# A change to a kernel

A Trainium2 kernel in raw Bass for eight cores. Each change is traced through the code before it is run; then its result is given, and at the end why.

## The inputs

From the reference program:

~~~python
D_MODEL = 1024
BATCH = 2
SEQ = 8192
DEPTH = 1
PLE_DIM = 256
D_MIX = D_MODEL
RET_HEADS = 4
RET_HEAD_DIM = 128
RET_WIDTH = RET_HEADS * RET_HEAD_DIM
RET_CHUNK = 128
MLA_HEADS = 8
MLA_NOPE_DIM = 64
MLA_ROPE_DIM = 32
MLA_QK_DIM = MLA_NOPE_DIM + MLA_ROPE_DIM
MLA_V_DIM = 64
MLA_Q_LORA = 384
MLA_KV_LORA = 256
Q_BLOCK = 128
IN_COLS = 4 * RET_WIDTH + MLA_Q_LORA + MLA_KV_LORA + MLA_ROPE_DIM
D_FF = ((8 * D_MODEL // 3 + 255) // 256) * 256
ROPE_BASE = 10000.0
EPS = 1e-6
def setup_inputs(seed: int = 0) -> dict:
    key = jax.random.key(seed)
    ks = jax.random.split(key, 24)
    L = DEPTH
    def nrm(k, shape, fan_in):
        return jax.random.normal(k, shape, jnp.float32) * (fan_in ** -0.5)
    def gain(k, shape):
        return 1.0 + 0.05 * jax.random.normal(k, shape, jnp.float32)
    return {
        "x": jax.random.normal(ks[0], (BATCH, SEQ, D_MODEL), jnp.float32),
        "p": jax.random.normal(ks[1], (DEPTH, BATCH, SEQ, PLE_DIM), jnp.float32),
        "positions": jnp.broadcast_to(jnp.arange(SEQ, dtype=jnp.int32)[None], (BATCH, SEQ)),
        "pre_mix_norm": gain(ks[2], (L, D_MODEL)),
        "w_in": nrm(ks[3], (L, D_MODEL, IN_COLS), D_MODEL),
        "ret_gn_w": gain(ks[4], (L, RET_WIDTH)),
        "mla_q_norm": gain(ks[5], (L, MLA_Q_LORA)),
        "w_uq": nrm(ks[6], (L, MLA_Q_LORA, MLA_HEADS * MLA_QK_DIM), MLA_Q_LORA),
        "mla_kv_norm": gain(ks[7], (L, MLA_KV_LORA)),
        "w_ukv": nrm(ks[8], (L, MLA_KV_LORA, MLA_HEADS * (MLA_NOPE_DIM + MLA_V_DIM)), MLA_KV_LORA),
        "w_o": nrm(ks[9], (L, D_MIX, D_MODEL), D_MIX),
        "post_mix_norm": gain(ks[10], (L, D_MODEL)),
        "pre_ffn_norm": gain(ks[11], (L, D_MODEL)),
        "w_gate": nrm(ks[12], (L, D_MODEL, D_FF), D_MODEL),
        "w_up": nrm(ks[13], (L, D_MODEL, D_FF), D_MODEL),
        "w_down": nrm(ks[14], (L, D_FF, D_MODEL), D_FF),
        "post_ffn_norm": gain(ks[15], (L, D_MODEL)),
        "w_ple_proj": nrm(ks[16], (L, PLE_DIM, D_MODEL), PLE_DIM),
        "ple_norm": gain(ks[17], (L, D_MODEL)),
        "w_ple_gate": nrm(ks[18], (L, D_MODEL, D_MODEL), D_MODEL),
        "b_ple_gate": 0.02 * jax.random.normal(ks[19], (L, D_MODEL), jnp.float32),
    }
~~~

## The kernel

This version passes the check below. Parts that the changes do not touch are left out, as marked.

~~~python
import contextlib
import math
import numpy as np
import concourse.bass as bass
import concourse.mybir as mybir
from concourse.bass_utils import run_bass_kernel_spmd
F32 = mybir.dt.float32
BF16 = mybir.dt.bfloat16
I32 = mybir.dt.int32
AF = mybir.ActivationFunctionType
ALU = mybir.AluOpType
D = 1024
S = 8192
NBLK = 64
NG = 8
NCH = 16
NOWN = 16
INC = 2720
DFF = 2816
NFC = 22
EPS = 1e-6
PI = math.pi
RET_LOGG = [math.log(1.0 - 2.0 ** (-5.0 - h)) for h in range(4)]
SM_SCALE = 1.0 / math.sqrt(96.0)
ACOLS = 53184
class Arena:
    def __init__(self, tile, ncols):
        self.t = tile
        self.n = ncols
        self.top = 0
    def f32(self, cols):
        off = self.top
        self.top += cols
        assert self.top <= self.n, ("arena overflow", self.top, self.n)
        return self.t[:, off:off + cols]
    def bf(self, cols):
        return self.f32((cols + 1) // 2).bitcast(BF16)[:, 0:cols]
    def i32(self, cols):
        return self.f32(cols).bitcast(I32)
class Chain:
    def __init__(self, e, sem, start=0):
        self.e = e
        self.sem = sem
        self.n = start
    def mark(self, ins):
        ins.then_inc(self.sem, 1)
        self.n += 1
    def settle(self):
        self.e.wait_ge(self.sem, self.n)
def build_program():
    nc = bass.Bass("TRN2", target_bir_lowering=False)
    def din(name, shape, dt=F32):
        return nc.dram_tensor(name, shape, dt, kind="ExternalInput").ap()
    x_all = din("x_all", [S, D])
    x_turned = din("x_turned", [NCH, 128, 8, 512])
    p_own = din("p_own", [NOWN * 128, 256])
    pos_all = din("pos_all", [128, NBLK], I32)
    chunk_end = din("chunk_end", [128, 8])
    before = din("before", [128, 8])
    amask = din("amask", [128, 8 * 256])
    rope_inv = din("rope_inv", [128, 80])
    pre_mix_norm = din("pre_mix_norm", [D])
    w_in = din("w_in", [D, INC])
    ret_gn_w = din("ret_gn_w", [512])
    mla_q_norm = din("mla_q_norm", [384])
    w_uq = din("w_uq", [384, 768])
    mla_kv_norm = din("mla_kv_norm", [256])
    w_ukv = din("w_ukv", [256, 1024])
    w_o = din("w_o", [D, D])
    post_mix_norm = din("post_mix_norm", [D])
    pre_ffn_norm = din("pre_ffn_norm", [D])
    w_gate = din("w_gate", [D, DFF])
    w_up = din("w_up", [D, DFF])
    w_down = din("w_down", [DFF, D])
    post_ffn_norm = din("post_ffn_norm", [D])
    w_ple_proj = din("w_ple_proj", [256, D])
    ple_norm = din("ple_norm", [D])
    w_ple_gate = din("w_ple_gate", [D, D])
    b_ple_gate = din("b_ple_gate", [D])
    out = nc.dram_tensor("out", [NOWN * 128, D], F32, kind="ExternalOutput").ap()
    hs = nc.dram_tensor("hs", [NOWN * 128, D], F32, kind="Internal").ap()
    hnd = nc.dram_tensor("hnd", [NOWN * 128, D], BF16, kind="Internal").ap()
    end = nc.dram_tensor("end", [NOWN * 128, D], F32, kind="Internal").ap()
    es = contextlib.ExitStack()
    def sem(name):
        return es.enter_context(nc.semaphore(name))
    A = Arena(es.enter_context(nc.sbuf_tensor("arena", [128, ACOLS], F32))[:, :], ACOLS)
    PS = es.enter_context(nc.psum_tensor("ps", [128, 4096], F32))[:, :]
    banks = [PS[:, i * 512:(i + 1) * 512] for i in range(8)]
    pairs = [PS[:, i * 1024:(i + 1) * 1024] for i in range(4)]
    cv = Chain(None, sem("v_self"))
    ca = Chain(None, sem("a_self"))
    cg = Chain(None, sem("g_self"))
    ident = A.bf(128)
    identf = A.f32(128)
    cmask = A.bf(128)
    ones_t = A.f32(128)
    epsc = A.f32(1)
    gam = A.f32(512)
    inv_m = A.f32(16)
    stat = A.f32(64)
    junk = A.bf(1024)
    pos_own_f = A.f32(NOWN)
    m_carry = A.top
    ckvnT = A.bf(2 * S)
    cqnT = A.bf(3 * 2048)
    KT_A = A.bf(S)
    retT = A.bf(4 * 2048)
    m_ph12 = A.top
    ck3 = ckvnT.rearrange("p (k t) -> p k t", k=2)
    cq3 = cqnT.rearrange("p (k t) -> p k t", k=3)
    rt3 = retT.rearrange("p (k t) -> p k t", k=4)
    w_in_sb = A.bf(8 * INC)
    w_in3 = w_in_sb.rearrange("p (k n) -> p k n", k=8)
    pmn = A.f32(8)
    XT = [A.bf(4096).rearrange("p (k t) -> p k t", k=8) for _ in range(2)]
    XS = [A.f32(1024) for _ in range(2)]
    KT1 = [A.f32(512) for _ in range(2)]
    KT2 = [A.f32(512) for _ in range(2)]
    QT1 = A.f32(512)
    QT2 = A.f32(512)
    KB = [A.bf(512) for _ in range(4)]
    VE0 = [A.bf(512) for _ in range(2)]
    VE = [None] + [A.bf(512) for _ in range(3)]
    VM = [None] + [A.bf(512) for _ in range(3)]
    qb = A.bf(512)
    qkT = A.bf(1024)
    PT = A.bf(512)
    yn = A.f32(512)
    SGT = [A.f32(512) for _ in range(2)]
    ro = A.bf(512)
    CS = [A.f32(640) for _ in range(2)]
    TA, TB = QT1[:, 0:320], QT2[:, 0:320]
    TC_, TD = A.f32(320), A.f32(320)
    TI = TC_.bitcast(I32)
    pos_i = A.i32(NBLK)
    pos_f = A.f32(NBLK)
    inv80 = A.f32(80)
    che = A.f32(8)
    bef = A.f32(8)
    dk = A.f32(32)
    gg = A.f32(8)
    xss = A.f32(NBLK)
    xv = A.f32(NBLK)
    xr2 = A.f32(NBLK)
    xsd = A.f32(NBLK)
    xr = A.f32(NBLK)
    xep = A.f32(NBLK)
    css = A.f32(NBLK)
    csd = A.f32(NBLK)
    crc = A.f32(NBLK)
    qst = A.f32(3 * NCH)
    dkr = [A.f32(16) for _ in range(2)]
    geps = [A.f32(4) for _ in range(2)]
    gnst = A.f32(48)
    Rst = A.f32(512)
    Tt = A.f32(512)
    Rsel = A.bf(512)
    ckvn = [A.bf(1024) for _ in range(2)]
    krs = [A.f32(128) for _ in range(2)]
    kr1 = A.f32(128)
    kr2 = A.f32(128)
    krst = A.bf(4 * 96)
    cqn = A.bf(384)
    ckv_f32 = ckvnT.bitcast(F32)
    stg0 = [ckv_f32[:, i * INC:(i + 1) * INC] for i in range(3)]
    w_in_src = w_in.rearrange("(k p) n -> p k n", p=128)
    dk4 = dk.rearrange("p (a s h) -> p a s h", a=2, s=4)
    gg3 = gg.rearrange("p (a h) -> p a h", a=2)
    che3 = che.rearrange("p (a s) -> p a s", a=2)
    krst3 = krst.rearrange("p (s d) -> p s d", s=4)
    def trig_args(e, mark, settle, posf, nb, half, inv, T):
        n = nb * half
        Aa, Bb, Cc, Dd = [t[:, 0:n] for t in T]
        Bi = Bb.bitcast(I32)
        a3 = Aa.rearrange("p (b j) -> p b j", b=nb)
        mark(e.tensor_tensor(out=a3, in0=posf.unsqueeze(2).to_broadcast([128, nb, half]),
                             in1=inv.unsqueeze(1).to_broadcast([128, nb, half]), op=ALU.mult))
        settle()
        mark(e.tensor_scalar(out=Bi, in0=Aa, scalar1=1.0 / (2 * PI), scalar2=None, op0=ALU.mult))
        settle()
        mark(e.tensor_copy(out=Cc, in_=Bi))
        settle()
        mark(e.scalar_tensor_tensor(out=Aa, in0=Cc, scalar=-2 * PI, in1=Aa, op0=ALU.mult, op1=ALU.add))
        settle()
        mark(e.tensor_scalar(out=Bb, in0=Aa, scalar1=PI, scalar2=-2 * PI, op0=ALU.is_gt, op1=ALU.mult))
        mark(e.tensor_scalar(out=Dd, in0=Aa, scalar1=PI / 2, scalar2=None, op0=ALU.add))
        settle()
        mark(e.tensor_tensor(out=Cc, in0=Aa, in1=Bb, op=ALU.add))
        settle()
        mark(e.tensor_scalar(out=Cc, in0=Cc, scalar1=-PI, scalar2=PI, op0=ALU.max, op1=ALU.min))
        mark(e.tensor_scalar(out=Bb, in0=Dd, scalar1=PI, scalar2=-2 * PI, op0=ALU.is_gt, op1=ALU.mult))
        settle()
        mark(e.tensor_tensor(out=Dd, in0=Dd, in1=Bb, op=ALU.add))
        settle()
        return e.tensor_scalar(out=Dd, in0=Dd, scalar1=-PI, scalar2=PI, op0=ALU.max, op1=ALU.min)
    def trig(e, nb, half, T, Cf, Sf):
        n = nb * half
        C3 = Cf.rearrange("p (b j) -> p b j", b=nb)
        S3 = Sf.rearrange("p (b j) -> p b j", b=nb)
        c3 = T[3][:, 0:n].rearrange("p (b j) -> p b j", b=nb)
        s3 = T[2][:, 0:n].rearrange("p (b j) -> p b j", b=nb)
        e.activation(out=C3[:, :, 0:half], in_=c3, func=AF.Sin)
        e.activation(out=C3[:, :, half:2 * half], in_=c3, func=AF.Sin)
        e.activation(out=S3[:, :, 0:half], in_=s3, func=AF.Sin, scale=-1.0)
        return e.activation(out=S3[:, :, half:2 * half], in_=s3, func=AF.Sin)
    NB = NBLK
    d_misc, d_pos = sem("d_misc"), sem("d_pos")
    d_w0 = [sem("d_w0_%d" % i) for i in range(3)]
    d_xT = [sem("d_xT%d" % i) for i in range(2)]
    d_x = [sem("d_x%d" % i) for i in range(2)]
    g_const, a_const, v_const, a_w, v_w, v_pos = sem("g_const"), sem("a_const"), sem("v_const"), sem("a_w"), sem("v_w"), sem("v_pos")
    g_trig, a_trig, a_sx, v_st, a_sd, v_xr = sem("g_trig"), sem("a_trig"), sem("a_sx"), sem("v_st"), sem("a_sd"), sem("v_xr")
    p_rk, p_rv, p_ck, p_rq, p_rg, p_cq = sem("p_rk"), sem("p_rv"), sem("p_ck"), sem("p_rq"), sem("p_rg"), sem("p_cq")
    v_rk, v_ve, v_vm, v_ck, v_rq, v_cqn, v_pt = (sem("v_rk"), sem("v_ve"), sem("v_vm"), sem("v_ck"), sem("v_rq"),
                                                 sem("v_cqn"), sem("v_pt"))
    a_rc, a_rcq, a_sg, a_tc, a_tk, a_qk, a_gn, a_cq, a_ro = (sem("a_rc"), sem("a_rcq"), sem("a_sg"), sem("a_tc"), sem("a_tk"),
                                                             sem("a_qk"), sem("a_gn"), sem("a_cq"), sem("a_ro"))
    g_kb, g_qb, g_kr, g_T, g_ro, v_R = sem("g_kb"), sem("g_qb"), sem("g_kr"), sem("g_T"), sem("g_ro"), sem("v_R")
    p_u, p_tc, p_tk, p_y, p_tq, p_s, p_tcq, p_tro = (sem("p_u"), sem("p_tc"), sem("p_tk"), sem("p_y"), sem("p_tq"), sem("p_s"),
                                                     sem("p_tcq"), sem("p_tro"))
    v_gn, v_yn = sem("v_gn"), sem("v_yn")
    def ve_of(n):
        return VE0[(n // 4) % 2] if n % 4 == 0 else VE[n % 4]
    def sp_stage1(e):
        e.dma_start(out=inv80, in_=rope_inv).then_inc(d_misc, 16)
        e.dma_start(out=inv_m, in_=rope_inv[:, 64:80]).then_inc(d_misc, 16)
        e.dma_start(out=pmn, in_=pre_mix_norm.rearrange("(k p) -> p k", p=128), allow_slow_non_contiguous=True).then_inc(d_misc, 16)
        e.dma_start(out=che, in_=chunk_end).then_inc(d_misc, 16)
        e.dma_start(out=bef, in_=before).then_inc(d_misc, 16)
        e.dma_start(out=pos_i, in_=pos_all).then_inc(d_pos, 16)
        for k in range(8):
            if k >= 3:
                j = k - 3
                e.wait_ge(a_w if j % 2 == 0 else v_w, j // 2 + 1)
            e.dma_start(out=stg0[k % 3], in_=w_in_src[:, k, :]).then_inc(d_w0[k % 3], 16)
            if k < 2:
                e.dma_start(out=XS[k], in_=x_all[k * 128:(k + 1) * 128, :]).then_inc(d_x[k], 16)
        for n in range(2, NB):
            e.wait_ge(a_sx, n - 1)
            e.dma_start(out=XS[n % 2], in_=x_all[n * 128:(n + 1) * 128, :]).then_inc(d_x[n % 2], 16)
    def pe_stage1(e):
        e.wait_ge(g_const, 1)
        def proj(n, c0, ncols, bank):
            xt = XT[(n // 4) % 2]
            t = slice((n % 4) * 128, (n % 4 + 1) * 128)
            for kc in range(8):
                ins = e.matmul(bank[:, 0:ncols], lhsT=xt[:, kc, t], rhs=w_in3[:, kc, c0:c0 + ncols], start=(kc == 0), stop=(kc == 7))
            return ins
        def project(n):
            c, s = n // 4, n % 4
            if s == 0:
                e.wait_ge(d_xT[c % 2], 16 * (c // 2 + 1))
            if s == 0:
# ... lines 255 to 324 left out
        def retained(c):
            e.wait_ge(a_tk, c + 1)
            e.wait_ge(v_pt, c + 1)
            e.wait_ge(v_R, c + 1)
            for h in range(4):
                hs_ = slice(h * 128, (h + 1) * 128)
                e.matmul(banks[7][:, hs_], lhsT=PT[:, hs_], rhs=VE0[c % 2][:, hs_], start=True, stop=False)
                ins = e.matmul(banks[7][:, hs_], lhsT=qkT[:, hs_], rhs=Rsel[:, hs_], start=False, stop=True)
            ins.then_inc(p_y, 1)
        def turn_qk(c):
            t6 = banks[6].bitcast(BF16)
            if c >= 1:
                e.wait_ge(a_tc, c)
            e.wait_ge(g_qb, c + 1)
            e.wait_ge(g_kb, 4 * c + 1)
            for h in range(4):
                e.transpose(out=t6[:, h * 128:(h + 1) * 128], in_=qb[:, h * 128:(h + 1) * 128], identity=ident)
            for h in range(4):
                ins = e.transpose(out=t6[:, 512 + h * 128:512 + (h + 1) * 128], in_=KB[0][:, h * 128:(h + 1) * 128], identity=ident)
            ins.then_inc(p_tq, 1)
        def inner(c):
            e.wait_ge(v_ck, 4 * c + 2)
            e.wait_ge(a_qk, c + 1)
            for h in range(4):
                hs_ = slice(h * 128, (h + 1) * 128)
                ins = e.matmul(banks[0][:, hs_], lhsT=qkT[:, 512 + h * 128:512 + (h + 1) * 128], rhs=qkT[:, hs_], start=True, stop=True)
            ins.then_inc(p_s, 1)
        def turn_cq(c):
            t6 = banks[6].bitcast(BF16)
            e.wait_ge(a_qk, c + 1)
            e.wait_ge(v_cqn, c + 1)
            for k in range(3):
                ins = e.transpose(out=t6[:, k * 128:(k + 1) * 128], in_=cqn[:, k * 128:(k + 1) * 128], identity=ident)
            ins.then_inc(p_tcq, 1)
        def turn_out(c):
            t6 = banks[6].bitcast(BF16)
            e.wait_ge(a_cq, min(c + 2, NCH))
            e.wait_ge(g_ro, c + 1)
            for h in range(4):
                ins = e.transpose(out=t6[:, h * 128:(h + 1) * 128], in_=ro[:, h * 128:(h + 1) * 128], identity=ident)
            ins.then_inc(p_tro, 1)
# ... lines 366 to 383 left out
        update(NB - 1)
        turn_latent(NCH - 1)
        retained(NCH - 1)
        e.wait_ge(a_tc, NCH)
        turn_out(NCH - 1)
    def act_stage1(e):
        ca.e = e
# ... lines 391 to 396 left out
        def squares(n):
            e.wait_ge(d_x[n % 2], 16 * (n // 2 + 1))
            e.activation(out=XS[n % 2], in_=XS[n % 2], func=AF.Square, accum_out=xss[:, n:n + 1]).then_inc(a_sx, 1)
        def tables(c):
            t = CS[c % 2]
            e.wait_ge(g_trig, c + 1)
            if c >= 2:
                e.wait_ge(v_rk, 4 * c - 4)
                e.wait_ge(v_rq, c - 1)
                e.wait_ge(g_kr, c - 1)
            e.activation(out=t[:, 0:320], in_=TD, func=AF.Sin, scale=-2 * PI)
            e.activation(out=t[:, 320:640], in_=TC_, func=AF.Sin, scale=-2 * PI).then_inc(a_trig, 1)
        def deviation(c):
            e.wait_ge(v_st, c + 1)
            e.activation(out=xsd[:, 4 * c:4 * c + 4], in_=xv[:, 4 * c:4 * c + 4], func=AF.Sqrt).then_inc(a_sd, 1)
# ... lines 412 to 420 left out
        for n in range(NB):
# ... lines 422 to 428 left out
            ca.mark(e.activation(out=junk[:, 0:256], in_=bank[:, 0:256], func=AF.Square, accum_out=css[:, n:n + 1]))
            ca.settle()
            e.activation(out=csd[:, n:n + 1], in_=css[:, n:n + 1], func=AF.Sqrt, bias=xep[:, n:n + 1], scale=1.0 / 256).then_inc(a_rc, 1)
            if s == 0:
                e.wait_ge(p_cq, c + 1)
                ca.mark(e.activation(out=junk[:, 0:384], in_=banks[1][:, 0:384], func=AF.Square, accum_out=qst[:, 3 * c:3 * c + 1]))
                ca.settle()
                e.activation(out=qst[:, 3 * c + 1:3 * c + 2], in_=qst[:, 3 * c:3 * c + 1], func=AF.Sqrt, bias=xep[:, n:n + 1], scale=1.0 / 384).then_inc(a_rcq, 1)
                e.wait_ge(v_xr, c + 1)
                if c >= 2:
                    e.wait_ge(g_ro, c - 1)
                e.activation(out=SGT[c % 2], in_=banks[0], func=AF.Silu, scale=xr[:, n:n + 1]).then_inc(a_sg, 1)
                if c + 1 < NCH:
                    tables(c + 1)
                if c >= 1:
                    e.wait_ge(p_tc, c)
                    e.copy(out=ck3[:, :, (c - 1) * 512:c * 512], in_=banks[6].bitcast(BF16).rearrange("p (k t) -> p k t", k=2)).then_inc(a_tc, 1)
                    e.wait_ge(p_tk, c)
                    e.copy(out=KT_A[64:96, (c - 1) * 512:c * 512], in_=banks[7].bitcast(BF16)[64:96, 0:512]).then_inc(a_tk, 1)
            if n + 6 < NB:
                squares(n + 6)
            if s == 1:
                e.wait_ge(p_tq, c + 1)
                e.copy(out=qkT, in_=banks[6].bitcast(BF16)).then_inc(a_qk, 1)
            if s == 2:
                if c + 1 < NCH:
                    deviation(c + 1)
                e.wait_ge(p_tcq, c + 1)
                e.copy(out=cq3[:, :, c * 128:(c + 1) * 128], in_=banks[6].bitcast(BF16)[:, 0:384].rearrange("p (k t) -> p k t", k=3)).then_inc(a_cq, 1)
            if s == 3 and c >= 1:
                e.wait_ge(p_tro, c)
                e.copy(out=rt3[:, :, (c - 1) * 128:c * 128], in_=banks[6].bitcast(BF16)[:, 0:512].rearrange("p (k t) -> p k t", k=4)).then_inc(a_ro, 1)
        c = NCH
        e.wait_ge(p_tc, c)
        e.copy(out=ck3[:, :, (c - 1) * 512:c * 512], in_=banks[6].bitcast(BF16).rearrange("p (k t) -> p k t", k=2)).then_inc(a_tc, 1)
        e.wait_ge(p_tk, c)
        e.copy(out=KT_A[64:96, (c - 1) * 512:c * 512], in_=banks[7].bitcast(BF16)[64:96, 0:512]).then_inc(a_tk, 1)
        e.wait_ge(v_gn, c)
        e.activation(out=gnst[:, 36:40], in_=gnst[:, 32:36], func=AF.Sqrt).then_inc(a_gn, 1)
        e.wait_ge(p_tro, c)
        e.copy(out=rt3[:, :, (c - 1) * 128:c * 128], in_=banks[6].bitcast(BF16)[:, 0:512].rearrange("p (k t) -> p k t", k=4)).then_inc(a_ro, 1)
    def dve_stage1(e):
        cv.e = e
        e.wait_ge(d_pos, 16)
        e.wait_ge(d_misc, 80)
        cv.mark(e.tensor_copy(out=pos_f, in_=pos_i))
        cv.mark(e.tensor_scalar(out=inv80, in0=inv80, scalar1=1.0 / (2 * PI), scalar2=None, op0=ALU.mult))
        cv.settle()
        e.tensor_copy(out=pos_own_f, in_=pos_f.rearrange("p (c s) -> p c s", s=4)[:, :, 0]).then_inc(v_pos, 1)
        e.wait_ge(a_const, 1)
        e.tensor_scalar(out=dk, in0=dk, scalar1=128.0 ** -0.5, scalar2=None, op0=ALU.mult)
        e.tensor_scalar(out=gg, in0=gg, scalar1=EPS, scalar2=None, op0=ALU.mult).then_inc(v_const, 1)
        def row_stats(c):
            q = slice(4 * c, 4 * c + 4)
            a = c % 2
            e.wait_ge(a_sx, 4 * c + 4)
            e.wait_ge(v_const, 1)
            if c >= 2:
                e.wait_ge(v_ve, 4 * c - 4)
                e.wait_ge(v_gn, c - 1)
            cv.mark(e.tensor_scalar(out=xv[:, q], in0=xss[:, q], scalar1=1.0 / 1024, scalar2=EPS, op0=ALU.mult, op1=ALU.add))
            cv.settle()
            cv.mark(e.reciprocal(out=xr2[:, q], in_=xv[:, q]))
            cv.mark(e.tensor_scalar(out=xep[:, q], in0=xv[:, q], scalar1=EPS, scalar2=None, op0=ALU.mult))
            cv.mark(e.tensor_scalar(out=geps[a], in0=gg3[:, a, :], scalar1=xv[:, 4 * c:4 * c + 1], scalar2=None, op0=ALU.mult))
            cv.settle()
            e.tensor_tensor(out=dkr[a].rearrange("p (s h) -> p s h", s=4), in0=dk4[:, a, :, :], in1=xr2[:, q].unsqueeze(2).to_broadcast([128, 4, 4]),
                            op=ALU.mult).then_inc(v_st, 1)
        def row_scale(c):
            q = slice(4 * c, 4 * c + 4)
            e.wait_ge(a_sd, c + 1)
            e.reciprocal(out=xr[:, q], in_=xsd[:, q]).then_inc(v_xr, 1)
        def rope_products(src, t, s, T1, T2):
            s4 = src.rearrange("p (h a d) -> p h a d", h=4, a=2)
            b4 = T2.rearrange("p (h a d) -> p h a d", h=4, a=2)
            C = t[:, s * 80:s * 80 + 64]
            Sn = t[:, 320 + s * 80:320 + s * 80 + 64]
            e.tensor_tensor(out=T1.rearrange("p (h d) -> p h d", h=8), in0=src.rearrange("p (h d) -> p h d", h=8),
                            in1=C.unsqueeze(1).to_broadcast([128, 8, 64]), op=ALU.mult)
            e.scalar_tensor_tensor(out=b4[:, :, 0, :], in0=s4[:, :, 1, :], scalar=-1.0, in1=Sn.unsqueeze(1).to_broadcast([128, 4, 64]), op0=ALU.mult, op1=ALU.mult)
            return e.tensor_tensor(out=b4[:, :, 1, :], in0=s4[:, :, 0, :], in1=Sn.unsqueeze(1).to_broadcast([128, 4, 64]), op=ALU.mult)
        def group_stats(c):
            e.wait_ge(p_y, c + 1)
            if c >= 1:
                e.wait_ge(v_yn, c)
            cv.settle()
            for h in range(4):
                cv.mark(e.bn_stats(out=gnst[:, h * 6:(h + 1) * 6], in_=banks[7][:, h * 128:(h + 1) * 128]))
            cv.settle()
            for h in range(4):
                cv.mark(e.bn_aggr(out=gnst[:, 24 + 2 * h:26 + 2 * h], in_=gnst[:, h * 6:(h + 1) * 6]))
            cv.settle()
            e.tensor_tensor(out=gnst[:, 32:36], in0=gnst[:, 24:32].rearrange("p (h t) -> p h t", h=4)[:, :, 1], in1=geps[c % 2], op=ALU.add).then_inc(v_gn, 1)
        def group_norm(c):
            e.wait_ge(a_gn, c + 1)
            cv.mark(e.reciprocal(out=gnst[:, 40:44], in_=gnst[:, 36:40]))
            if c >= 1:
                e.wait_ge(g_ro, c)
            cv.settle()
            for h in range(4):
                ins = e.tensor_scalar(out=yn[:, h * 128:(h + 1) * 128], in0=banks[7][:, h * 128:(h + 1) * 128],
                                      scalar1=gnst[:, 24 + 2 * h:25 + 2 * h], scalar2=gnst[:, 40 + h:41 + h], op0=ALU.subtract, op1=ALU.mult)
            ins.then_inc(v_yn, 1)
        def carry_on(c):
            e.wait_ge(p_u, 4 * c + 4)
            e.wait_ge(g_T, c + 1)
            if c >= 1:
                e.wait_ge(p_y, c)
            e.tensor_tensor(out=Rsel, in0=Tt, in1=banks[5], op=ALU.add)
            e.tensor_tensor(out=Rst, in0=Tt, in1=banks[4], op=ALU.add).then_inc(v_R, 1)
        for k in range(1, 8, 2):
            e.wait_ge(d_w0[k % 3], 16 * (k // 3 + 1))
            e.tensor_scalar(out=w_in3[:, k, :], in0=stg0[k % 3], scalar1=pmn[:, k:k + 1], scalar2=None, op0=ALU.mult).then_inc(v_w, 1)
        row_stats(0)
        row_scale(0)
        for n in range(NB):
            c, s = n // 4, n % 4
            t = CS[c % 2]
            rk, rv, ck = [banks[((0, 6, 9, 13)[s] + i) % 4] for i in range(3)]
            e.wait_ge(a_trig, c + 1)
            e.wait_ge(p_rk, n + 1)
            if n >= 2:
                e.wait_ge(g_kb, n - 1)
            rope_products(rk, t, s, KT1[n % 2], KT2[n % 2]).then_inc(v_rk, 1)
            if s == 2 and c >= 1:
                group_norm(c - 1)
            e.wait_ge(p_rv, n + 1)
            e.wait_ge(v_st, c + 1)
            if n >= 4:
                e.wait_ge(p_u, n - 3)
            if s == 0 and c >= 2:
                e.wait_ge(p_y, c - 1)
            e.tensor_tensor(out=ve_of(n).rearrange("p (h d) -> p h d", h=4), in0=rv.rearrange("p (h d) -> p h d", h=4),
                            in1=dkr[c % 2][:, s * 4:s * 4 + 4].unsqueeze(2).to_broadcast([128, 4, 128]), op=ALU.mult).then_inc(v_ve, 1)
            e.wait_ge(a_rc, n + 1)
            cv.mark(e.reciprocal(out=crc[:, n:n + 1], in_=csd[:, n:n + 1]))
            if s >= 1:
                e.wait_ge(v_ve, n + 1)
                e.tensor_scalar(out=VM[s], in0=VE[s], scalar1=bef[:, (c % 2) * 4 + s:(c % 2) * 4 + s + 1], scalar2=None, op0=ALU.mult).then_inc(v_vm, 1)
            if s == 0 and c >= 2:
                e.wait_ge(p_tc, c - 1)
                e.wait_ge(g_kr, c - 1)
            cv.settle()
            e.wait_ge(v_xr, c + 1)
            e.tensor_scalar(out=ckvn[c % 2][:, s * 256:(s + 1) * 256], in0=ck[:, 0:256], scalar1=crc[:, n:n + 1], scalar2=None, op0=ALU.mult)
            e.tensor_scalar(out=krs[c % 2][:, s * 32:(s + 1) * 32], in0=ck[:, 256:288], scalar1=xr[:, n:n + 1], scalar2=None, op0=ALU.mult).then_inc(v_ck, 1)
            if s == 0:
                e.wait_ge(p_rq, c + 1)
                if c >= 1:
                    e.wait_ge(g_qb, c)
                rope_products(banks[3], t, 0, QT1, QT2).then_inc(v_rq, 1)
                e.wait_ge(a_rcq, c + 1)
                cv.mark(e.reciprocal(out=qst[:, 3 * c + 2:3 * c + 3], in_=qst[:, 3 * c + 1:3 * c + 2]))
                if c >= 1:
                    e.wait_ge(p_tcq, c)
                cv.settle()
                e.tensor_scalar(out=cqn, in0=banks[1][:, 0:384], scalar1=qst[:, 3 * c + 2:3 * c + 3], scalar2=None, op0=ALU.mult).then_inc(v_cqn, 1)
                if c >= 1:
                    carry_on(c - 1)
            if s == 1 and c >= 1:
                group_stats(c - 1)
            if s == 2:
                if c + 1 < NCH:
                    row_stats(c + 1)
                e.wait_ge(p_s, c + 1)
                if c >= 1:
                    e.wait_ge(p_y, c)
                e.tensor_tensor(out=PT.rearrange("p (h c) -> p h c", h=4), in0=banks[0].rearrange("p (h c) -> p h c", h=4),
                                in1=cmask.unsqueeze(1).to_broadcast([128, 4, 128]), op=ALU.mult).then_inc(v_pt, 1)
            if s == 3 and c + 1 < NCH:
                row_scale(c + 1)
        carry_on(NCH - 1)
        group_stats(NCH - 1)
        group_norm(NCH - 1)
    def pool_stage1(e):
        cg.e = e
        for c in range(2):
            e.dma_start(out=XT[c], in_=x_turned[c]).then_inc(d_xT[c], 16)
        cg.mark(e.memset(ones_t, 1.0))
        cg.mark(e.memset(epsc, EPS))
        for h in range(4):
            cg.mark(e.memset(gam[:, h * 128:(h + 1) * 128], math.exp(512 * RET_LOGG[h])))
        cg.mark(e.memset(krst, 0.0))
        cg.mark(e.memset(Rst, 0.0))
        cg.settle()
        cg.mark(e.affine_select(out=identf, in_=ones_t, pattern=[[-1, 128]], compare_op=ALU.is_equal, fill=0.0, base=0, channel_multiplier=1))
        cg.mark(e.affine_select(out=cmask, in_=ones_t, pattern=[[1, 128]], compare_op=ALU.is_ge, fill=0.0, base=0, channel_multiplier=-1))
        cg.settle()
        e.tensor_copy(out=ident, in_=identf).then_inc(g_const, 1)
        e.wait_ge(v_pos, 1)
        e.memset(TA, 0.0).then_inc(g_const, 1)
        e.wait_ge(g_const, 2)
        def turns(c):
            if c >= 1:
                e.wait_ge(a_trig, c)
                e.wait_ge(g_qb, c)
            cg.settle()
            cg.mark(e.tensor_tensor(out=TA.rearrange("p (b j) -> p b j", b=4), in0=pos_f[:, 4 * c:4 * c + 4].unsqueeze(2).to_broadcast([128, 4, 80]),
                                    in1=inv80.unsqueeze(1).to_broadcast([128, 4, 80]), op=ALU.mult))
            cg.settle()
            cg.mark(e.tensor_copy(out=TI, in_=TA))
            cg.settle()
            cg.mark(e.tensor_copy(out=TB, in_=TI))
            cg.settle()
            cg.mark(e.tensor_tensor(out=TA, in0=TA, in1=TB, op=ALU.subtract))
            cg.settle()
            cg.mark(e.tensor_scalar(out=TB, in0=TA, scalar1=0.25, scalar2=None, op0=ALU.add))
            cg.mark(e.tensor_scalar(out=TC_, in0=TA, scalar1=0.5, scalar2=None, op0=ALU.is_gt))
            cg.settle()
            cg.mark(e.tensor_scalar(out=TD, in0=TB, scalar1=0.5, scalar2=None, op0=ALU.is_gt))
            cg.mark(e.tensor_tensor(out=TC_, in0=TC_, in1=TA, op=ALU.subtract))
            cg.settle()
            e.tensor_tensor(out=TD, in0=TD, in1=TB, op=ALU.subtract).then_inc(g_trig, 1)
        def rope_key(c):
            t = CS[c % 2]
            k4 = krs[c % 2].rearrange("p (s a d) -> p s a d", s=4, a=2)
            a4 = kr1.rearrange("p (s a d) -> p s a d", s=4, a=2)
            b4 = kr2.rearrange("p (s a d) -> p s a d", s=4, a=2)
            C = t[:, 0:320].rearrange("p (s d) -> p s d", s=4)[:, :, 64:80]
            Sn = t[:, 320:640].rearrange("p (s d) -> p s d", s=4)[:, :, 64:80]
            e.wait_ge(v_ck, 4 * c + 4)
            if c >= 1:
                e.wait_ge(g_kr, c)
            for a in range(2):
                cg.mark(e.tensor_tensor(out=a4[:, :, a, :], in0=k4[:, :, a, :], in1=C, op=ALU.mult))
                cg.mark(e.tensor_tensor(out=b4[:, :, a, :], in0=k4[:, :, 1 - a, :], in1=Sn, op=ALU.mult))
            if c >= 1:
                e.wait_ge(p_tk, c)
            cg.settle()
            e.tensor_tensor(out=krst3[:, :, 64:80], in0=a4[:, :, 0, :], in1=b4[:, :, 0, :], op=ALU.subtract)
            e.tensor_tensor(out=krst3[:, :, 80:96], in0=a4[:, :, 1, :], in1=b4[:, :, 1, :], op=ALU.add).then_inc(g_kr, 1)
        def gated(c):
            e.wait_ge(v_yn, c + 1)
            e.wait_ge(a_sg, c + 1)
            if c >= 1:
                e.wait_ge(p_tro, c)
            e.tensor_tensor(out=ro, in0=yn, in1=SGT[c % 2], op=ALU.mult).then_inc(g_ro, 1)
        turns(0)
        for n in range(NB):
            c, s = n // 4, n % 4
            if s == 0 and c >= 1:
                rope_key(c - 1)
            e.wait_ge(v_rk, n + 1)
            if n >= 4:
                e.wait_ge(p_u, n - 3)
            if s == 0 and c >= 1:
                e.wait_ge(p_tq, c)
            e.tensor_tensor(out=KB[s], in0=KT1[n % 2], in1=KT2[n % 2], op=ALU.add).then_inc(g_kb, 1)
            if s == 0:
                if c >= 1 and c + 1 < NCH:
                    e.wait_ge(p_ck, 4 * c)
                    e.dma_start(out=XT[(c + 1) % 2], in_=x_turned[c + 1]).then_inc(d_xT[(c + 1) % 2], 16)
                e.wait_ge(v_rq, c + 1)
                if c >= 1:
                    e.wait_ge(p_tq, c)
                e.tensor_tensor(out=qb, in0=QT1, in1=QT2, op=ALU.add).then_inc(g_qb, 1)
            if s == 1:
                if c >= 1:
                    e.wait_ge(v_R, c)
                e.tensor_tensor(out=Tt, in0=Rst, in1=gam, op=ALU.mult).then_inc(g_T, 1)
                if c + 1 < NCH:
                    turns(c + 1)
            if s == 2 and c >= 1:
                gated(c - 1)
        rope_key(NCH - 1)
        gated(NCH - 1)
    with nc.Block() as stage1:
        stage1.sync(sp_stage1)
        stage1.tensor(pe_stage1)
        stage1.scalar(act_stage1)
        stage1.vector(dve_stage1)
        stage1.gpsimd(pool_stage1)
    A.top = m_ph12
    mlaT = A.bf(4 * 2048)
    mla3 = mlaT.rearrange("p (k t) -> p k t", k=4)
    w_o_sb = A.bf(8 * 1024)
    w_o3 = w_o_sb.rearrange("p (k n) -> p k n", k=8)
    m_E = A.top
    w_ukv_sb = A.bf(2 * 1024)
    w_ukv3 = w_ukv_sb.rearrange("p (k n) -> p k n", k=2)
    wkv4 = w_ukv_sb.rearrange("p (k h t d) -> p k h t d", k=2, h=8, t=2)
    w_uq_sb = A.bf(3 * 768)
    w_uq3 = w_uq_sb.rearrange("p (k n) -> p k n", k=3)
    wq4 = w_uq_sb.rearrange("p (k h d) -> p k h d", k=3, h=8)
    w_rot = A.bf(3 * 768)
    w_rot3 = w_rot.rearrange("p (k n) -> p k n", k=3)
    wr4 = w_rot.rearrange("p (k h d) -> p k h d", k=3, h=8)
    cosT = A.f32(2048)
    sinT = A.f32(2048)
    u12 = A.f32(1024)
    u1, u2 = u12[:, 0:512], u12[:, 512:1024]
    T4q = [u12[:, i * 256:(i + 1) * 256] for i in range(4)]
    m_E6 = A.top
    KT_B = A.bf(S)
    Vp = A.bf(NBLK * 2 * 66)
    Vp4 = Vp.rearrange("p (b a d) -> p b a d", b=NBLK, a=2)
    kvn = A.f32(2)
    qn = A.f32(3)
    gnw = A.f32(4)
    QT = A.bf(2 * 2048)
    QT3 = QT.rearrange("p (a t) -> p a t", a=2)
    am = A.bf(8 * 256)
    am3 = am.rearrange("p (i q) -> p i q", i=8)
    PTS = [A.bf(1024) for _ in range(3)]
    onrm = A.bf(256)
    o_sb = A.f32(256)
    rden = A.f32(256)
    Cq = A.f32(NOWN * 32)
    Sq = A.f32(NOWN * 32)
    padc = A.f32(96)
    pads = A.f32(96)
    E4 = m_E
    assert m_E6 - m_E == 6 * 1408
    wg3 = A.t[:, m_carry:m_carry + 11264].bitcast(BF16).rearrange("p (k n) -> p k n", k=8)
    wu3 = A.t[:, E4:E4 + 11264].bitcast(BF16).rearrange("p (k n) -> p k n", k=8)
    w_o_src = w_o.rearrange("(k p) n -> p k n", p=128)
    wg_src = w_gate.rearrange("(k p) n -> p k n", p=128)
    wu_src = w_up.rearrange("(k p) n -> p k n", p=128)
    d_wo, d_wg, d_wu, g_wo = sem("d_wo"), sem("d_wg"), sem("d_wu"), sem("g_wo")
    d_aw, d_an = sem("d_aw"), sem("d_an")
    g_rot, g_vp, g_pad = sem("g_rot"), sem("g_vp"), sem("g_pad")
    v_am, v_kv, v_uq, v_rot, v_kb = sem("v_am"), sem("v_kv"), sem("v_uq"), sem("v_rot"), sem("v_kb")
    v_tq, a_tq, v_padd, p_pad, v_cs = sem("v_tq"), sem("a_tq"), sem("v_padd"), sem("p_pad"), sem("v_cs")
    p_kv, a_ev, v_ev = sem("p_kv"), sem("a_ev"), sem("v_ev")
    p_q, a_q, v_q = sem("p_q"), sem("a_q"), sem("v_q")
    p_sc, a_exp, p_pv, p_acc, a_o, v_rd, p_bc, v_on = (sem("p_sc"), sem("a_exp"), sem("p_pv"), sem("p_acc"), sem("a_o"),
                                                       sem("v_rd"), sem("p_bc"), sem("v_on"))
    KTS = [KT_A, KT_B]
    NKV = 48
    steps = []
    for g in range(NG):
        for a in range(2):
            for kp in range(2 * (g + 1)):
                steps.append((g, a, kp))
    NST = len(steps)
    def last(t):
        g, a, kp = steps[t]
        return kp == 2 * (g + 1) - 1
    def sp_stage2(e):
        e.dma_start(out=kvn, in_=mla_kv_norm.rearrange("(k p) -> p k", p=128), allow_slow_non_contiguous=True).then_inc(d_an, 16)
        e.dma_start(out=gnw, in_=ret_gn_w.rearrange("(k p) -> p k", p=128), allow_slow_non_contiguous=True).then_inc(d_an, 16)
        e.dma_start(out=qn, in_=mla_q_norm.rearrange("(k p) -> p k", p=128), allow_slow_non_contiguous=True).then_inc(d_an, 16)
    def pool_stage2(e):
        e.dma_start(out=w_ukv3, in_=w_ukv.rearrange("(k p) n -> p k n", p=128)).then_inc(d_aw, 16)
        e.dma_start(out=w_uq3, in_=w_uq.rearrange("(k p) n -> p k n", p=128)).then_inc(d_aw, 16)
        e.dma_start(out=am, in_=amask).then_inc(d_aw, 16)
        e.memset(w_rot, 0.0).then_inc(g_rot, 1)
        e.memset(padc, 0.0)
        e.memset(pads, 0.0).then_inc(g_pad, 1)
        e.memset(Vp4[:, :, :, 64:65], 1.0).then_inc(g_vp, 1)
        for k in range(0, 8, 4):
            e.dma_start(out=w_o3[:, k:k + 4, :], in_=w_o_src[:, k:k + 4, :]).then_inc(d_wo, 16)
        e.wait_ge(d_wo, 32)
        e.wait_ge(d_an, 48)
        for k in range(4):
            ins = e.tensor_scalar(out=w_o3[:, k, :], in0=w_o3[:, k, :], scalar1=gnw[:, k:k + 1], scalar2=None, op0=ALU.mult)
        ins.then_inc(g_wo, 1)
        e.wait_ge(p_q, 32)
        for k in range(8):
            e.dma_start(out=wg3[:, k, :], in_=wg_src[:, k, :]).then_inc(d_wg, 16)
        e.wait_ge(v_q, 32)
        for k in range(6):
            e.dma_start(out=wu3[:, k, :], in_=wu_src[:, k, :]).then_inc(d_wu, 16)
    def pe_stage2(e):
        for ib in range(NOWN):
            e.wait_ge(v_padd, ib + 1)
            if ib >= 6:
                e.wait_ge(v_cs, ib - 5)
            e.transpose(out=banks[ib % 6][0:96, 0:128], in_=padc, identity=identf)
            e.transpose(out=banks[ib % 6][0:96, 128:256], in_=pads, identity=identf).then_inc(p_pad, 1)
        e.wait_ge(v_kv, 1)
        e.wait_ge(v_rot, 1)
        e.wait_ge(v_am, 1)
        e.wait_ge(g_vp, 1)
        e.wait_ge(v_cs, NOWN)
        def keys_values(hp):
            for u in range(NKV):
                w = hp * NKV + u
                if u >= 6:
                    e.wait_ge(a_ev if w % 2 == 0 else v_ev, (w - 6) // 2 + 1)
                ps = banks[u % 6]
                if u < 32:
                    h, tt = 2 * hp + u // 16, u % 16
                    for kc in range(2):
                        ins = e.matmul(ps[0:64, :], lhsT=w_ukv3[:, kc, h * 128:h * 128 + 64], rhs=ck3[:, kc, tt * 512:(tt + 1) * 512], start=(kc == 0), stop=(kc == 1))
                else:
                    for j in range(4):
                        blk = (u - 32) * 4 + j
                        for kc in range(2):
                            ins = e.matmul(ps[:, j * 128:(j + 1) * 128], lhsT=ck3[:, kc, blk * 128:(blk + 1) * 128], rhs=wkv4[:, kc, 2 * hp:2 * hp + 2, 1, :], start=(kc == 0), stop=(kc == 1))
                ins.then_inc(p_kv, 1)
            e.wait_ge(a_ev, (hp + 1) * NKV // 2)
            e.wait_ge(v_ev, (hp + 1) * NKV // 2)
        def queries(hp):
            for w in range(8):
                h, tt = 2 * hp + w // 4, w % 4
                if w >= 3:
                    e.wait_ge(v_q, hp * 8 + w - 2)
                    e.wait_ge(a_q, hp * 8 + w - 2)
                for ps, wt in ((banks[2 * (w % 3)], w_uq3), (banks[2 * (w % 3) + 1], w_rot3)):
                    for kc in range(3):
                        ins = e.matmul(ps[0:96, :], lhsT=wt[:, kc, h * 96:(h + 1) * 96], rhs=cq3[:, kc, tt * 512:(tt + 1) * 512], start=(kc == 0), stop=(kc == 2))
                ins.then_inc(p_q, 1)
            e.wait_ge(v_q, (hp + 1) * 8)
            e.wait_ge(a_q, (hp + 1) * 8)
        def scores(hp, t):
            g, a, kp = steps[t]
            ps = pairs[t % 3]
            for j in range(4):
                blk = 4 * kp + j
                ins = e.matmul(ps[:, j * 256:(j + 1) * 256], lhsT=KTS[a][0:96, blk * 128:(blk + 1) * 128], rhs=QT3[0:96, a, g * 256:(g + 1) * 256],
                               start=True, stop=(blk < 8 * g))
                if blk >= 8 * g:
                    ins = e.matmul(ps[:, j * 256:(j + 1) * 256], lhsT=ident, rhs=am3[:, blk - 8 * g, :], start=False, stop=True)
            ins.then_inc(p_sc, 1)
        def denominators(r):
            e.wait_ge(v_rd, r + 1)
            e.matmul(banks[6 + r % 2][0:64, 256:512], lhsT=ones_t[64:65, 0:64], rhs=rden[64:65, :], start=True, stop=True).then_inc(p_bc, 1)
        def values(hp, t):
            g, a, kp = steps[t]
            r = 16 * hp + 2 * g + a
            acc = banks[6 + r % 2]
            if kp == 0 and r >= 2:
                e.wait_ge(v_on, r - 1)
            e.wait_ge(a_exp, hp * NST + t + 1)
            for j in range(4):
                blk = 4 * kp + j
                ins = e.matmul(acc[0:65, 0:256], lhsT=Vp4[:, blk, a, 0:65], rhs=PTS[t % 3][:, j * 256:(j + 1) * 256], start=(blk == 0), stop=(blk == 8 * g + 7))
            ins.then_inc(p_pv, 1)
            return r
# ... lines 859 to 978 left out
    def at_f32(off, cols):
        assert off + cols <= ACOLS, ("arena overflow", off + cols)
        return A.t[:, off:off + cols]
    def at_bf(off, cols):
        return at_f32(off, (cols + 1) // 2).bitcast(BF16)[:, 0:cols]
    KA = m_carry + 11264
    RT = KA + 4096
    XW = E4 + 11264
    wd3 = at_bf(RT, NFC * 1024).rearrange("p (k n) -> p k n", k=NFC)
    bc_post = at_f32(KA, 1024)
    HX = [at_f32(KA + 1024, 1024), at_f32(KA + 2048, 1024), at_f32(XW, 1024)]
    TM = [at_f32(XW + 1024, 1024), at_f32(XW + 2048, 1024)]
    HN = [at_bf(XW + 3072 + i * 512, 1024) for i in range(2)]
    HT = [at_bf(XW + 4096 + i * 512, 1024) for i in range(2)]
    pfn = at_f32(XW + 5120, 8)
    d_m3 = sem("d_m3")
    d_x3 = [sem("d_x3_%d" % i) for i in range(3)]
# ... lines 996 to 999 left out
    def own(ib):
        return slice(ib * 128, (ib + 1) * 128)
    def st_m(i):
        return stat[:, (i % 4) * 4:(i % 4) * 4 + 4]
    def st_h(i):
        return stat[:, 16 + (i % 4) * 4:20 + (i % 4) * 4]
    def sp_stage3(e):
        e.dma_start(out=bc_post, in_=post_mix_norm.partition_broadcast(128)).then_inc(d_m3, 16)
        e.dma_start(out=pfn, in_=pre_ffn_norm.rearrange("(k p) -> p k", p=128), allow_slow_non_contiguous=True).then_inc(d_m3, 16)
        def rows(i):
            if i >= 3:
                e.wait_ge(d_hs[i % 3], 16 * (i // 3))
                e.wait_ge(v_hn, i - 2)
            e.dma_start(out=HX[i % 3], in_=x_all[i * 512:i * 512 + 128, :]).then_inc(d_x3[i % 3], 16)
        def turned(i):
            e.wait_ge(v_hT, i + 1)
            e.dma_start(out=hnd[own(i), :], in_=HT[i % 2]).then_inc(d_hn[i % 2], 16)
# ... lines 1017 to 1034 left out
        def turn(i):
            e.wait_ge(v_hn, i + 1)
            if i >= 2:
                e.wait_ge(v_hT, i - 1)
            tb = banks[4 + i % 2].bitcast(BF16)
            for kc in range(8):
                ins = e.transpose(out=tb[:, kc * 128:(kc + 1) * 128], in_=HN[i % 2][:, kc * 128:(kc + 1) * 128], identity=ident)
            ins.then_inc(p_hT, 1)
# ... lines 1043 to 1056 left out
        def stat_h(j):
            e.wait_ge(g_h, j + 1)
            ca.settle()
            ca.mark(e.activation(out=junk, in_=HX[j % 3], func=AF.Square, accum_out=st_h(j)[:, 0:1]))
            ca.settle()
            e.activation(out=st_h(j)[:, 2:3], in_=st_h(j)[:, 0:1], func=AF.Sqrt, bias=epsc, scale=1.0 / 1024).then_inc(a_rh, 1)
# ... lines 1063 to 1071 left out
    def dve_stage3(e):
        cv.e = e
        e.wait_ge(d_m3, 32)
        def norm_h(j):
            e.wait_ge(a_rh, j + 1)
            cv.mark(e.reciprocal(out=st_h(j)[:, 3:4], in_=st_h(j)[:, 2:3]))
            if j >= 2:
                e.wait_ge(p_hT, j - 1)
            cv.settle()
            e.tensor_scalar(out=HN[j % 2], in0=HX[j % 3], scalar1=st_h(j)[:, 3:4], scalar2=None, op0=ALU.mult).then_inc(v_hn, 1)
        def turned(j):
            e.wait_ge(p_hT, j + 1)
            if j >= 2:
                e.wait_ge(d_hn[j % 2], 16 * (j // 2))
            e.tensor_tensor(out=HT[j % 2].rearrange("p (k t) -> p k t", k=8), in0=banks[4 + j % 2].bitcast(BF16).rearrange("p (k t) -> p k t", k=8),
                            in1=pfn.unsqueeze(2).to_broadcast([128, 8, 128]), op=ALU.mult).then_inc(v_hT, 1)
        for i in range(NOWN):
            e.wait_ge(a_rm, i + 1)
# ... lines 1090 to 1101 left out
    def pool_stage3(e):
        for k in range(6, 8):
            e.dma_start(out=wu3[:, k, :], in_=wu_src[:, k, :]).then_inc(d_wu, 16)
        for i in range(NOWN):
            e.wait_ge(d_x3[i % 3], 16 * (i // 3 + 1))
            e.wait_ge(v_mx, i + 1)
            e.tensor_tensor(out=HX[i % 3], in0=HX[i % 3], in1=TM[i % 2], op=ALU.add).then_inc(g_h, 1)
# ... lines 1109 to 1115 left out
    HR = [at_f32(KA + 1024, 1024), at_f32(KA + 2048, 1024)]
# ... lines 1117 to 1120 left out
    SGM = [at_f32(XW + 7680, 512), at_f32(XW + 8192, 512)]
# ... lines 1122 to 1127 left out
    NEAR = 9
# ... lines 1129 to 1131 left out
    GG = [at_f32(XW + 7680, 1024), bc_pf]
    HB = [at_bf(XW + i * 512, 1024) for i in range(2)]
# ... lines 1134 to 1145 left out
    def st_d(n):
        return stat[:, 32 + (n % 4) * 4:36 + (n % 4) * 4]
    def st_e(n):
        return stat[:, 48 + (n % 4) * 4:52 + (n % 4) * 4]
# ... lines 1150 to 1153 left out
        def rows(n):
            if n >= 2:
                e.wait_ge(d_h2[n % 2], 16 * (n // 2))
            e.dma_start(out=HR[n % 2], in_=hs[own(n), :]).then_inc(d_hr[n % 2], 16)
        def last_rows(n, sem_):
            e.dma_start(out=H2B[n], in_=hs[own(n), :]).then_inc(sem_, 16)
            e.dma_start(out=EN[n], in_=end[own(n), :]).then_inc(sem_, 16)
# ... lines 1161 to 1234 left out
        def turn(i):
            e.wait_ge(a_hb, i + 1)
            if i < 2:
                e.wait_ge(v_dn, NOWN - 1)
            else:
                e.wait_ge(v_h2T, i - 1)
            tb = banks[4 + i % 2].bitcast(BF16)
            for kc in range(8):
                ins = e.transpose(out=tb[:, kc * 128:(kc + 1) * 128], in_=HB[i % 2][:, kc * 128:(kc + 1) * 128], identity=ident)
            ins.then_inc(p_h2T, 1)
# ... lines 1245 to 1282 left out
        def narrow(i):
            if i < NEAR:
                e.wait_ge(d_near[i // 3], 96)
            else:
                e.wait_ge(d_far[i - NEAR], 32)
            if i >= 2:
                e.wait_ge(p_h2T, i - 1)
            e.copy(out=HB[i % 2], in_=H2B[i]).then_inc(a_hb, 1)
# ... lines 1291 to 1330 left out
        def turned(i):
            e.wait_ge(p_h2T, i + 1)
            if i >= 2:
                e.wait_ge(p_gt, i - 1)
            e.tensor_copy(out=H2T[i % 2].rearrange("p k t -> p (k t)"), in_=banks[4 + i % 2].bitcast(BF16)).then_inc(v_h2T, 1)
# ... lines 1336 to 1375 left out
_NC_CACHE = {}
def _rope_inv():
    inv_r = (1.0 / (np.float32(10000.0) ** (np.arange(64, dtype=np.float32) / np.float32(64)))).astype(np.float32)
    inv_m = (1.0 / (np.float32(10000.0) ** (np.arange(16, dtype=np.float32) / np.float32(16)))).astype(np.float32)
    return np.ascontiguousarray(np.broadcast_to(np.concatenate([inv_r, inv_m])[None, :], (128, 80))).astype(np.float32)
def _own_blocks(j):
    blks = []
    for g in range(NG):
        blks.append(8 * g + j)
        blks.append(8 * g + 7 - j)
    return blks
def _key_blocks(j):
    order = []
    for t, own in enumerate(_own_blocks(j)):
        order += [own] + [b for b in range(4 * t, 4 * t + 4) if b != own]
    return order
def core_rows(c):
    return c // 4, _own_blocks(c % 4)
def kernel(**inputs):
# ... lines 1395 to 1399 left out
    W = {n: np.ascontiguousarray(np.asarray(inputs[n], dtype=np.float32)[0]) for n in wnames}
# ... lines 1401 to 1405 left out
    for c in range(8):
# ... lines 1407 to 1412 left out
        m = {
            "x_all": xp.reshape(S, D),
            "x_turned": np.ascontiguousarray(xp.reshape(NCH, 512, 8, 128).transpose(0, 3, 2, 1)),
            "p_own": np.ascontiguousarray(p[b][rows]),
            "pos_all": np.ascontiguousarray(positions[b].reshape(NBLK, 128)[keys].T),
# ... lines 1418 to 1447 left out
~~~

## The check

Each version is built for the chip and then run in the instruction-level simulator with its race detector on. The run must end, and the outputs must be finite and agree with the reference within bounds. A version can fail by a data race, a semaphore race, a deadlock, NaN or inf, wrong values, a read of memory that it has not written, or a refusal by the build. The simulator fills memory that was never written with NaN and refuses most reads of bytes that still belong to an earlier tile.

## Change 1, to the kernel above

~~~diff
--- before.py
+++ after.py
@@ -101,6 +101,7 @@
     stat = A.f32(64)
     junk = A.bf(1024)
     pos_own_f = A.f32(NOWN)
+    pfn = A.f32(8)
     m_carry = A.top
     ckvnT = A.bf(2 * S)
     cqnT = A.bf(3 * 2048)
@@ -576,6 +577,7 @@
                 e.wait_ge(p_rq, c + 1)
                 if c >= 1:
                     e.wait_ge(g_qb, c)
+                e.wait_ge(g_trig, min(c + 2, NCH))
                 rope_products(banks[3], t, 0, QT1, QT2).then_inc(v_rq, 1)
                 e.wait_ge(a_rcq, c + 1)
                 cv.mark(e.reciprocal(out=qst[:, 3 * c + 2:3 * c + 3], in_=qst[:, 3 * c + 1:3 * c + 2]))
@@ -621,7 +623,8 @@
         def turns(c):
             if c >= 1:
                 e.wait_ge(a_trig, c)
-                e.wait_ge(g_qb, c)
+            if c >= 2:
+                e.wait_ge(g_qb, c - 1)
             cg.settle()
             cg.mark(e.tensor_tensor(out=TA.rearrange("p (b j) -> p b j", b=4), in0=pos_f[:, 4 * c:4 * c + 4].unsqueeze(2).to_broadcast([128, 4, 80]),
                                     in1=inv80.unsqueeze(1).to_broadcast([128, 4, 80]), op=ALU.mult))
@@ -664,6 +667,7 @@
                 e.wait_ge(p_tro, c)
             e.tensor_tensor(out=ro, in0=yn, in1=SGT[c % 2], op=ALU.mult).then_inc(g_ro, 1)
         turns(0)
+        turns(1)
         for n in range(NB):
             c, s = n // 4, n % 4
             if s == 0 and c >= 1:
@@ -686,8 +690,8 @@
                 if c >= 1:
                     e.wait_ge(v_R, c)
                 e.tensor_tensor(out=Tt, in0=Rst, in1=gam, op=ALU.mult).then_inc(g_T, 1)
-                if c + 1 < NCH:
-                    turns(c + 1)
+                if c + 2 < NCH:
+                    turns(c + 2)
             if s == 2 and c >= 1:
                 gated(c - 1)
         rope_key(NCH - 1)
~~~

### Trace

1. Hunks in order.
 - `pfn = A.f32(8)` goes before `m_carry = A.top`; every later arena offset moves by 8 fp32 columns.
 - `dve_stage1`, s == 0: new `e.wait_ge(g_trig, min(c + 2, NCH))` before the query `rope_products` into QT1 and QT2.
 - `turns(c)`: `g_qb >= c` becomes `g_qb >= c - 1`, only for c >= 2.
 - Pool calls `turns(1)` before its loop.
 - The loop calls `turns(c + 2)` instead of `turns(c + 1)`. Buffers concerned: TA/TB (alias QT1/QT2), TC_/TI, TD.

2. Space. Before `m_carry`: 64+128+64+128+1+512+16+64+512+16+8 = 1513. The next four buffers take 8192+3072+4096+4096, so `m_ph12` = 20969. From `w_in_sb` to SGT and `ro` the top reaches 46961; CS, TC_, TD give 48881; the small tables through `gnst` give 49857; Rst, Tt, Rsel give 51137; ckvn, krs, kr1, kr2, krst, cqn give 53057. That is 212228 bytes against 212736 (53184 columns). Stage 2: `m_E` = 29161, `m_E6 - m_E` = 8448 = 6·1408, end 52402. It fits. Stages 3 and 4: `XW` = 40425, the printed SGM and GG end at 49129, and `wd3` ends at 28137, below `E4`. Some stage 4 placements are left out and are not guessed at.

3. Does the new `pfn` shadow anything? `pfn = at_f32(XW + 5120, 8)` rebinds the same local before stage 3 is built, and the DMA in `sp_stage3` fills that one before the `d_m3` wait in `dve_stage3`. No printed line reads the early eight columns. The shift is 32 bytes, so element alignment holds.

4. First trips. `turns(0)` ends with g_trig = 1; `tables(0)` reads TD and TC_ and gives a_trig = 1. `turns(1)` waits `a_trig >= 1`, so turns(0)'s last read of TB and `tables(0)` are both over. It waits for no g_qb; could it overwrite query products in QT1? The DVE at c = 0 waits `g_trig >= 2`, the end of `turns(1)`, before its first QT1 write. No overlap is possible.

5. Middle trip, pool chunk c = 5. `qb` for chunk 5 waits `v_rq >= 6`, reads QT1/QT2 and sets g_qb = 6. At s == 1 `turns(7)` waits `a_trig >= 7` and `g_qb >= 6`: chunk 5's products have been read. The DVE at chunk 6 waits `g_trig >= 8`, the end of `turns(7)`. Inside `turns`, the last `cg.settle()` covers the TC_ operation that reads TA, and the final TD operation, which reads TB, carries the increment. The alias is ordered both ways.

6. TC_/TD: `turns(7)` writes them after a_trig = 7, hence after `tables(6)` read them. `tables(6)` itself waits `g_trig >= 7`, and g_trig cannot reach 8 before a_trig is 7. So ACT never sees the next chunk's angles. g_trig has one producer, which orders its own increments through a_trig, and nothing clears it.

7. `tables(c+1)` formerly waited indirectly for pool chunk c, s == 1. Is a CS guard lost? CS[(c+1)%2] was read by chunk c-1: key products, queries and `rope_key(c-1)`. The explicit waits come to `v_rk >= 4c`, `v_rq >= c`, `g_kr >= c`, one for each reader. The removed turns in chunk 14 also took a pool wait on a_trig; `rope_key` still has `v_ck >= 4c + 4`, behind a DVE `a_trig >= c + 1`.

8. Could the reversed dependency deadlock? Pool at chunk c, s == 1 now waits for ACT's `tables(c+1)` at chunk c, s == 0. Pool reaches it after `v_rk >= 4c + 2`, which the DVE issues after its wait `a_rcq >= c + 1`. ACT then needs v_xr = c+1 (DVE chunk c-1), g_ro = c-1 (pool chunk c-1), g_trig = c+2 (pool chunk c-1), v_rk, v_rq from chunk c-1, and g_kr = c from `rope_key(c-1)`, which pool ran at s == 0. Everything is behind pool already. Lines 422 to 428 are left out, but they precede ACT's a_rcq increment for this chunk, so they have been passed.

9. The DVE's new wait: at n = 4c with c >= 1 it already waited `g_kb >= 4c - 1`, issued by pool after `turns(c+1)`, so no new cycle. At c = 0 `turns(1)` needs only a_trig = 1, which the DVE waited for too, and pool's setup.

10. Last trips: c = 13 runs `turns(15)`, g_trig = 16; c = 14 and 15 wait for min(16, 16) and min(17, 16), both met. Sixteen calls feed sixteen `tables`.

11. Forecast: no printed fault. The riskiest new access is the early write of TA over QT1, closed by `e.wait_ge(g_trig, min(c + 2, NCH))` on one side and `g_qb >= c - 1` on the other. The remaining doubt is the unseen stage 4 layout, now 8 columns higher. A pass is expected.

Verdict before the run: it passes the check (chance of passing: 88 in 100).

### Result

The version passed the check. It also gave the right result on a Trainium2 chip.

## Why change 1 passed

A near version failed with a data race:

~~~text
RaceCondition: Single-core race (core 0)
WRITE(arena) without proper synchronization with prior op WRITE(arena) which is Pool instruction #31, but this WRITE is only synchronized with Pool instructions through #27.
Prior Instruction I-6834 :  PL TensorTensor out=[dt.float32@arena_set+40049:[[53184, 128], [1, 320]]] in=[dt.float32@arena_set+40049:[[53184, 128], [1, 320]], dt.float32@arena_set+40561:[[53184, 128], [1, 320]]] op=AluOpType.subtract  update:S[g_self]++1
[cut]
~~~

From that version to this one:

~~~diff
--- before.py
+++ after.py
@@ -578,4 +578,5 @@
                 if c >= 1:
                     e.wait_ge(g_qb, c)
+                e.wait_ge(g_trig, min(c + 2, NCH))
                 rope_products(banks[3], t, 0, QT1, QT2).then_inc(v_rq, 1)
                 e.wait_ge(a_rcq, c + 1)
~~~

The place that could most easily break is the alias `TA, TB = QT1[:, 0:320], QT2[:, 0:320]`. In the kernel before the change, chunk c's DVE wait `e.wait_ge(a_trig, c + 1)` protected it: it stands behind `tables(c)` and so behind `turns(c)`, the newest angles written by then, while `turns(c + 1)` waited for `g_qb >= c + 1`.

Running `turns` one chunk earlier removes that cover. At chunk 0, a_trig = 1 follows only `turns(0)`, and `turns(1)` no longer waits for g_qb. `e.wait_ge(g_trig, min(c + 2, NCH))` restores it: the query products wait for the end of `turns(1)`. In the other direction, `g_qb >= c - 1` holds later turns behind the `qb` read.

The near version lacks only that wait. Its prior write is the subtraction into TA at column 40049, where QT1 begins. Pool #27 to #31 is a gap of four; the subtraction is the fourth operation of `turns`, so #27 is likely the end of `turns(0)` and #31 lies in `turns(1)`. The later write is not named; it is likely the first `rope_products` write to QT1 at chunk 0. The rule, from code and message: with no barrier between, a write over aliased scratch that another engine wrote needs a wait that covers its last writer.

The trace in hindsight. The forecast was right. Step 4 decided it: it asked whether `turns(1)` could overwrite QT1 and closed the question with the DVE wait `g_trig >= 2`, the line the near version lacks. Step 5 closed the opposite direction with g_qb. The recount gives 1513, 20969, 53057, 52402 and 49129 columns again, as well as sixteen `turns` calls. Step 8 could not read lines 422 to 428 but rightly placed them before ACT's `a_rcq` increment, and step 2 left some stage 4 placements open; the pass settles both for this version.

To carry over. When a producer is moved one iteration earlier and its scratch aliases another engine's buffer, check at the first trip whether the old indirect wait still covers the newest scratch write, and check the reuse wait in the other direction.
